# A change to a kernel

A Trainium2 kernel in raw Bass. Each change is traced through the code before it is run; then its result is given, and at the end why.

## The inputs

From the reference program:

~~~python
D_MODEL = 1024
BATCH = 1
SEQ = 512
DEPTH = 1
SB_HEADS = 8
SB_HEAD_DIM = 64
SB_WIDTH = SB_HEADS * SB_HEAD_DIM
MLA_HEADS = 8
MLA_NOPE_DIM = 64
MLA_ROPE_DIM = 32
MLA_V_DIM = 64
MLA_Q_RANK = 384
MLA_KV_RANK = 256
MLA_WIDTH = MLA_HEADS * MLA_V_DIM
MLA_QK_DIM = MLA_NOPE_DIM + MLA_ROPE_DIM
Q_BLOCK = 128
ROPE_BASE = 10000.0
EPS = 1e-6
SPLITS = (SB_WIDTH, SB_WIDTH, SB_WIDTH, SB_WIDTH,
          MLA_Q_RANK, MLA_KV_RANK, MLA_ROPE_DIM, MLA_WIDTH,
          D_MODEL, D_MODEL)
IN_WIDTH = int(sum(SPLITS))
SPLIT_POINTS = tuple(int(v) for v in np.cumsum(SPLITS)[:-1])
PLE_DIM = 256
MIX_WIDTH = D_MODEL
GDN_WIDTH = D_MODEL // 2
GDN_HEAD_DIM = 128
GDN_HEADS = GDN_WIDTH // GDN_HEAD_DIM
FOX_WIDTH = MIX_WIDTH - GDN_WIDTH
FOX_HEAD_DIM = 64
FOX_HEADS = FOX_WIDTH // FOX_HEAD_DIM
CONV_WIDTH = 4
CHUNK = 64
D_FF = -(-8 * D_MODEL // (3 * 256)) * 256
IN_SIZES = [3 * GDN_WIDTH, GDN_WIDTH, GDN_HEADS, GDN_HEADS, 3 * FOX_WIDTH, FOX_HEADS]
def setup_inputs(seed=0):
    out = dict(first_inputs(seed))
    for name, value in second_inputs(seed + 1).items():
        if name != "x":
            out[name + "_2"] = value
    return out
def setup_inputs(seed=0):
    import zlib
    import numpy as np
    out = dict(_drawn_inputs(seed))
    spreads = {}
    factors = {'b_ada': 7.882,
     'norm_gain': 8.0,
     'q_norm_gain': 8.0,
     'w_uq': 5.191,
     'kv_norm_gain': 8.0,
     'ple_norm_w_2': 3.625}
    for name, (base, spread) in spreads.items():
        noise = np.random.default_rng([zlib.crc32(name.encode()), seed]).standard_normal(out[name].shape)
        drawn = base * np.exp(spread * noise) if base else spread * noise
        out[name] = __import__('jax').numpy.asarray(drawn.astype(out[name].dtype))
    for name, factor in factors.items():
        out[name] = (out[name] * factor).astype(out[name].dtype)
    return out
~~~

## The kernel

This version passes the check below. Parts that the changes do not touch are left out, as marked.

~~~python
import math
from contextlib import ExitStack
import concourse.bass as bass
import numpy as np
from concourse import mybir
F32 = mybir.dt.float32
F32R = mybir.dt.float32r
I32 = mybir.dt.int32
BF16 = mybir.dt.bfloat16
ALU = mybir.AluOpType
ACT = mybir.ActivationFunctionType
AX = mybir.AxisListType
S = 512
D = 1024
NB = D // 128
EPS = 1e-6
NEG = -float(2 ** 100)
FFB = 22
EXPLN = "natural_log_exp_and_others"
SILU = "silu_and_others"
O_IDENT, O_NIDENT, O_ONES, O_NONES, O_TRI, O_COL = 0, 128, 256, 384, 512, 640
NCST = 648
R_MC, R_MS, R_MG = (128 * i for i in range(3))
NRC = 384
G_LM, G_LT = 0, 640
NGC = 768
V_NG, V_BA, V_AN, V_FN, V_PN, V_LN = 0, 8, 32, 40, 48, 56
V_QN, V_KN, V_GN, V_CV = 64, 67, 69, 70
V_DT, V_FB, V_AL, V_N1 = 118, 119, 120, 121
NVEC = 129
def chunks():
# ... lines 32 to 48 left out
    for j in range(FFB):
        out += [("gt", j, 8, 128), ("up", j, 8, 128)]
    for m in range(NB):
        out += [("dn", 3 * m, 8, 128), ("dn", 3 * m + 1, 8, 128), ("dn", 3 * m + 2, 6, 128)]
    out += [("pg", i, 8, 128) for i in range(8)]
    return out
def build(nc, w_all, cst_d, rc_d, gc_d, rm_d, vec_d, x_d, c_d, pos_d, ada_d, p_d, out_d, dump=None):
    PLAN = chunks()
# ... lines 57 to 61 left out
    with top:
        def sem(n):
            return top.enter_context(nc.semaphore(n))
        queue = {e: [] for e in "SGATV"}
        done = {e: sem("s_" + n) for e, n in zip("GATV", ("pool", "act", "pe", "dve"))}
        count = {e: 0 for e in "GATV"}
        def op(e, fn, *waits, inc=True):
            queue[e].append((waits, fn, inc))
            if inc:
                count[e] += 1
                return (done[e], count[e])
            return None
        def V(fn, *w): return op("V", fn, *w)
        def A(fn, *w): return op("A", fn, *w)
        def G(fn, *w): return op("G", fn, *w)
        def T(fn, *w, inc=False): return op("T", fn, *w, inc=inc)
        dsem = {}
        def DMA(name, dst, src, *w):
            if name not in dsem:
                dsem[name] = [sem("d_" + name), 0]
            d = dsem[name]
            d[1] += 16
            s = d[0]
            queue["S"].append((w, lambda e: e.dma_start(dst, src).then_inc(s, 16), False))
            return (s, d[1])
# ... lines 87 to 108 left out
        def GDMA(name, dst, src, *w):
            s = sem("d_" + name)
            queue["G"].append((w, lambda e: e.dma_start(dst, src).then_inc(s, 16), False))
            return (s, 16)
        def sb(stack, name, shape, dt=F32):
            return stack.enter_context(nc.sbuf_tensor(name, shape, dt))
        PB = [top.enter_context(nc.psum_tensor(f"pb{i}", [128, 512], F32)) for i in range(8)]
        free = [[] for _ in range(8)]
        cst = sb(top, "cst", [128, NCST])
        vec = sb(top, "vec", [128, NVEC])
        xT = sb(top, "xT", [128, NB, S])
        NRAW, NHL, LOOK = 3, 4, 2
        raw = sb(top, "raw", [128, NRAW, 1024])
# ... lines 122 to 127 left out
        rsb = sb(top, "rsb", [128, S])
        tmpf = sb(top, "tmpf", [128, 2, S])
        mod = sb(top, "mod", [128, 24])
        sc8 = sb(top, "sc8", [128, 16])
        epsc = sb(top, "epsc", [128, 5])
        t_cst = DMA("cst", cst[:, :], cst_d)
# ... lines 134 to 136 left out
        def cb(o):
            return cst[:, o:o + 128]
        def fr(ap):
            return ap.bitcast(F32)
        def vc(i, p0=0, p1=128):
            return vec[p0:p1, i:i + 1]
# ... lines 143 to 152 left out
        class Stream:
            def __init__(self):
                self.dma, self.cv, self.next = 0, 0, 0
                self.tok, self.conv = {}, {}
                self.rawfree = [[] for _ in range(NRAW)]
                self.hlfree = [[] for _ in range(NHL)]
                self.hl = 0
            def load(self, i):
                if i != self.dma or i >= len(PLAN):
                    return
                self.dma += 1
                _, _, kb, n = PLAN[i]
                r = i % NRAW
                src = w_all[OFF[i]:OFF[i] + 128 * kb * n].rearrange("(p n) -> p n", p=128)
                self.tok[i] = DMA(f"raw{r}", raw[:, r, 0:kb * n], src, *self.rawfree[r])
            def convert(self, upto):
                while self.cv < min(upto, len(PLAN)):
# ... lines 170 to 180 left out
                    src = raw[:, r, 0:w]
                    hi, lo = whi[:, h, 0:w], wlo[:, h, 0:w]
                    th = A(lambda e, a=hi, b=src: e.activation(a, b, ACT.Copy), self.tok[i], *self.hlfree[h])
                    tl = V(lambda e, a=lo, b=src, c=fr(hi): e.tensor_tensor(a, b, c, ALU.subtract),
                           th, *self.hlfree[h])
                    self.rawfree[r] = [th, tl]
                    self.load(i + NRAW)
                    self.conv[i] = (h, tl, hi.rearrange("p (k n) -> p k n", k=kb),
                                    lo.rearrange("p (k n) -> p k n", k=kb))
            def get(self, name, idx, look=LOOK):
                while PLAN[self.next][0] == "ada":
                    self.next += 1
                i = self.next
                assert PLAN[i][:2] == (name, idx), (PLAN[i], name, idx)
                self.next += 1
                self.convert(i + 1 + look)
                h, tl, hi, lo = self.conv.pop(i)
                return hi, lo, tl, h
        st = Stream()
        gate_tok = []
        def ada_gate(w, i, tw):
            t = V(lambda e: e.tensor_tensor_reduce(out=gjunk[0][:, :], in0=w, in1=gcb[0][:, :], scale=1.0, scalar=0.0,
                                                   op0=ALU.mult, op1=ALU.add, accum_out=mod[:, i:i + 1]),
                  tw, *gcb[1], *gate_tok[-1:])
            gate_tok.append(t)
            return t
        gjunk, gcb = [None], [None, []]
        def mm3(out, lh, ll, rh, rl, start, stop, *w):
            T(lambda e: e.matmul(out, lh, rl, start=start, stop=False, skip_group_check=True), *w)
            T(lambda e: e.matmul(out, ll, rh, start=False, stop=False, skip_group_check=True))
            return T(lambda e: e.matmul(out, lh, rh, start=False, stop=stop, skip_group_check=True), inc=True)
        def project(name, idx, m, bank, act, n0=0, kbs=None, start=True, stop=True, chunk=None, order=None, ktok=None):
            hi, lo, tw, slot = chunk or st.get(name, idx)
            ah, al, at_ = act
            kbs = list(kbs or range(hi.shape[1]))
            qs_ = list(order or range(len(kbs)))
            for q in qs_:
                k, first = kbs[q], q == qs_[0]
                w = [at_[k]]
                if first:
                    w += [tw] + (free[bank] if start else [])
                t = mm3(PB[bank][0:m, :], hi[:, q, n0:n0 + m], lo[:, q, n0:n0 + m], ah[:, k, :], al[:, k, :],
                        start and first, stop and q == qs_[-1], *w)
                if ktok is not None:
# ... lines 225 to 227 left out
        def group(items):
            return [(st.get(name, idx, look=0), m, bank) for name, idx, m, bank in items]
        def project_group(chs, act, order=range(8)):
# ... lines 231 to 233 left out
            for k in order:
                for (hi, lo, tw, slot), m, bank in chs:
                    w = [at_[k]] + ([tw] + free[bank] if k == order[0] else [])
                    t = mm3(PB[bank][0:m, :], hi[:, k, 0:m], lo[:, k, 0:m], ah[:, k, :], al[:, k, :],
                            k == order[0], k == order[-1], *w)
                    if k == order[-1]:
# ... lines 240 to 243 left out
        def project_nat(name, count_, kper, banks, act):
            ah, al, at_ = act
            last = count_ * kper - 1
            for c in range(count_):
                hi, lo, tw, slot = st.get(name, c)
                for q in range(kper):
                    k = c * kper + q
                    for t in range(4):
                        cs = slice(128 * t, 128 * t + 128)
                        w = [at_[k], tw] + (free[banks[t]] if k == 0 else [])
                        tok = mm3(PB[banks[t]][:, :], ah[:, k, cs], al[:, k, cs], hi[:, q, :], lo[:, q, :],
                                  k == 0, k == last, *w)
                st.hlfree[slot] = [tok]
            return tok
        def split(f, hi, lo, tf, *w):
            th = A(lambda e: e.activation(hi, f, ACT.Copy), tf, *w)
            return V(lambda e: e.tensor_tensor(lo, f, fr(hi), ALU.subtract), th, tf, *w)
        sqfree = [[], []]
        sqn = [0]
        def square_in(src, first, tsrc, *w):
            i = sqn[0] % 2
            sqn[0] += 1
            dst = ssq[:, :] if first else sq[:, i, :]
            ts = A(lambda e: e.activation(dst, src, ACT.Square), tsrc, *w, *([] if first else sqfree[i]))
            if not first:
                prev = square_in.tok
                ts = V(lambda e: e.tensor_tensor(ssq[:, :], ssq[:, :], dst, ALU.add), ts, prev)
                sqfree[i] = [ts]
            square_in.tok = ts
            return ts
        ssq_read = [[]]
        def rsqrt_rows(bank, n, eps_n, dst, tsrc, bias=0.0, src=None, *w, more=None):
            src = ssq[:, :] if src is None else src
            tm = T(lambda e: e.matmul(PB[bank][:, :], ones, src, start=True, stop=more is None), tsrc, *free[bank], inc=True)
            if more:
                tm = T(lambda e: e.matmul(PB[bank][:, :], ones, more[0], start=False, stop=True), more[1], inc=True)
            tl = A(lambda e: e.activation(dst, PB[bank][:, :], ACT.Ln, bias=eps_n, scale=1.0 / n), tm, *w)
            free[bank] = [tl]
            te = A(lambda e: e.activation(dst, dst, ACT.Exp, scale=-0.5, bias=bias), tl)
            return te, tm
        def last_square(src, tsrc):
            i = sqn[0] % 2
            sqn[0] += 1
            return (sq[:, i, :], A(lambda e: e.activation(sq[:, i, :], src, ACT.Square), tsrc, *sqfree[i])), i
        def fence():
            return [(done[e], count[e]) for e in "GATV" if count[e]]
        def norm_split(gcol, te, tok_x, hhi, hlo, hfree, rs=None, then=None):
            rs = rsb[:, :] if rs is None else rs
            toks, reads = [], []
            fb = [[], []]
            for b in range(NB):
                t = tmpf[:, b % 2, :]
                tf = V(lambda e, t=t, b=b: e.scalar_tensor_tensor(t, xT[:, b, :], gcol(b), rs, ALU.mult, ALU.mult),
                       te, tok_x[b], *fb[b % 2], *hfree)
                reads.append(tf)
                tl = split(t, hhi[:, b, :], hlo[:, b, :], tf, *hfree)
                fb[b % 2] = [tl]
                toks.append(tl)
                if b == 0 and then:
                    then()
# ... lines 304 to 310 left out
        def preload(name, *w):
            queue["A"].append((w, lambda e: e.preload_act_table_set(name), False))
        ple = nc.dram_tensor("ple_scratch", (D, S), F32, kind="Internal").ap()
        one = ExitStack()
        with one:
            zs = sb(one, "zs", [128, 8, S])
            cosk, sink = (sb(one, n, [128, S]) for n in ("cosk", "sink"))
            krs = sb(one, "krs", [96, S])
            gbt = sb(one, "gbt", [128, NB, S])
            hhi = sb(one, "hhi", [128, NB, S], F32R)
            hlo = sb(one, "hlo", [128, NB, S], F32R)
            gst = ExitStack()
            cbt = sb(gst, "cbt", [128, D])
# ... lines 324 to 328 left out
            adab = sb(pre, "adab", [128, 8, D])
# ... lines 330 to 334 left out
            t_pos = GDMA("pos", posi[:, :], pos_d.to_broadcast([128, S]))
            t_x = [DMA(f"x{b}", xT[:, b, :], x_d[b * 128:b * 128 + 128, :]) for b in range(NB)]
            t_p = DMA("p", pf[:, :, :], p_d.rearrange("(a p) n -> p a n", p=128))
            for i in range(NRAW):
                st.load(i)
            def ada_rows(n):
                return ada_d[128 * (n // 2) + 1024 * (n % 2):128 * (n // 2) + 1024 * (n % 2) + 128, :]
            t_ada = [DMA(f"ada{n}", adab[:, n, :], ada_rows(n)) for n in range(8)]
            t = G(lambda e: e.tensor_copy(ang[:, :], posi[:, :]), t_pos)
            t = G(lambda e: e.tensor_scalar(ang[:, :], ang[:, :], cst[:, O_COL:O_COL + 1], None, ALU.mult), t, t_cst)
            parts, rest = [], 2 * math.pi
            for _ in range(4):
                q = 2.0 ** (math.floor(math.log2(rest)) - 11)
                parts.append(math.floor(rest / q) * q)
                rest -= parts[-1]
            for step_ in (2048.0, 1.0):
                t = G(lambda e, s_=step_: e.tensor_scalar(rn[:, :], ang[:, :], 1 / (2 * math.pi * s_), 12582912.0,
                                                          ALU.mult, ALU.add), t)
                t = G(lambda e: e.tensor_scalar(rn[:, :], rn[:, :], 12582912.0, None, ALU.subtract), t)
                for pt in parts:
                    t = G(lambda e, k=-step_ * pt: e.tensor_scalar(rk[:, :], rn[:, :], k, None, ALU.mult), t)
                    t = G(lambda e: e.tensor_tensor(ang[:, :], ang[:, :], rk[:, :], ALU.add), t)
            lim = float(np.float32(3.1415925))
            t_ang = G(lambda e: e.tensor_scalar(ang[:, :], ang[:, :], lim, -lim, ALU.min, ALU.max), t)
            preload(EXPLN)
            for b in range(NB):
                i = b % 2
                ts = A(lambda e, b=b, i=i: e.activation(sq[:, i, :], xT[:, b, :], ACT.Square), t_x[b], *sqfree[i])
                tm = T(lambda e, b=b, i=i: e.matmul(PB[7][:, :], ones, sq[:, i, :], start=b == 0, stop=b == 7),
                       ts, t_cst, inc=True)
                sqfree[i] = [tm]
            tl = A(lambda e: e.activation(rsb[:, :], PB[7][:, :], ACT.Ln, bias=eps_c, scale=1.0 / D), tm, t_eps)
            te = A(lambda e: e.activation(rsb[:, :], rsb[:, :], ACT.Exp, scale=-0.5), tl)
            free[7] = [tl]
            t_xr = [V(lambda e, b=b: e.tensor_tensor(xT[:, b, :], xT[:, b, :], rsb[:, :], ALU.mult), te, t_x[b])
                    for b in range(NB)]
            tpl = [split(pf[:, k, :], phi[:, k, :], plo[:, k, :], t_p) for k in range(2)]
            gjunk[0], gcb[0], gcb[1] = junk, cbt, [t_c]
            t_ple = []
            for i in range(2):
                ch = st.get("pp", i, 2 - i)
                for q in range(4):
                    m = 4 * i + q
                    b = m % 4
                    tp = project(None, None, 128, b, (phi, plo, tpl), n0=128 * q, chunk=ch)
                    te = A(lambda e, m=m, b=b: e.activation(zs[:, m, :], PB[b][:, :], ACT.Copy, scale=0.5), tp, t_rc)
                    free[b] = [te]
                    t_ple.append(DMA("ple", ple[128 * m:128 * m + 128, :], zs[:, m, :], te))
            t_ple = t_ple[-1]
            t_bc = V(lambda e: e.tensor_scalar(sc8[:, 0:8], vec[:, V_BA + 8:V_BA + 16], 1.0, None, ALU.add), t_vec)
            th, fb, t_xused = [], [[], []], []
            chs = group([("sbq", 0, 128, 0)])
            for b in range(NB):
                if b == 3:
                    chs += group([("sbq", i, 128, i) for i in range(1, 4)])
                for n in (2 * b, 2 * b + 1):
                    t = V(lambda e, n=n: e.tensor_tensor_reduce(
                        out=junk[:, :], in0=adab[:, n % 8, :], in1=cbt[:, :], scale=1.0, scalar=0.0, op0=ALU.mult,
                        op1=ALU.add, accum_out=mod[:, n // 2 + 8 * (n % 2):n // 2 + 8 * (n % 2) + 1]),
                        t_ada[n], t_c, *gate_tok[-1:])
                    gate_tok.append(t)
                    if n < 8:
                        t_ada.append(DMA(f"ada{8 + n}", adab[:, n, :], ada_rows(8 + n), t))
                t1 = V(lambda e, b=b: e.tensor_tensor(mod[:, b:b + 1], mod[:, b:b + 1], vc(V_BA + b), ALU.add), t, t_vec)
                t2 = V(lambda e, b=b: e.scalar_tensor_tensor(sc8[:, b:b + 1], mod[:, 8 + b:9 + b], sc8[:, b:b + 1],
                                                             vc(V_NG + b), ALU.add, ALU.mult), t, t_bc)
                y = tmpf[:, b % 2, :]
                tf = V(lambda e, y=y, b=b: e.tensor_scalar(y, xT[:, b, :], sc8[:, b:b + 1], mod[:, b:b + 1],
                                                           ALU.mult, ALU.add), t1, t2, t_xr[b], *fb[b % 2])
                t_xused.append(tf)
                tl = split(y, hhi[:, b, :], hlo[:, b, :], tf)
                fb[b % 2] = [tl]
                th.append(tl)
            h1 = (hhi, hlo, th)
            if dump: dump("h1", [(hhi, "r")], DMA, fence, emit)
            def drain(g):
                for _ in g:
                    pass
            def step(g, n=1):
                for _ in range(n):
                    next(g, None)
            ring = [0]
            def nextbank(n=4):
                b = ring[0] % n
                ring[0] += 1
                return b
            preload(SILU)
            ts = A(lambda e: e.activation(sink[:, :], ang[:, :], ACT.Sin), t_ang, t_rc)
            tc = A(lambda e: e.activation(rn[:, :], ang[:, :], ACT.Abs), t_ang)
            t_cos = A(lambda e: e.activation(cosk[:, :], rn[:, :], ACT.Sin, scale=-1.0, bias=hpi_c), tc, t_eps)
            preload(EXPLN)
            t_rope = V(lambda e: e.tensor_scalar(sink[:, :], sink[:, :], cst[:, O_COL + 1:O_COL + 2], None, ALU.mult), ts)
            f_pre = fence()
            pre.close()
            gax = xT
            LEN = [512, 384, 256, 128]
            BK = [0, 1, 2, 1]
            BO = [0, 0, 0, 384]
            SO = [0, 512, 1024, 896]
            THIRDS = ((0, 512), (1, 512), (2, 256))
            qs = 96 ** -0.5
            SWAP = [(i + 16) % 32 for i in range(32)]
            rope_free, rope_pool = [[*fb[0], *fb[1]], [t_xr[-1]]], []
            ropes, square_reads = [0], {}
            tga, tgb, tzs, tcq = [None] * 8, [None] * 8, [None] * 8, [None] * 5
            late = {}
            def rope(bank, dst, tp, *w):
                i = ropes[0] % 2
                ropes[0] += 1
                buf = (tmpf, sq)[i]
                if i:
                    w0 = (*sqfree[0], *sqfree[1])
                else:
                    w0 = ()
                x, r0, r1 = PB[bank][64:96, :], buf[64:96, 0, :], buf[64:96, 1, :]
                t1 = V(lambda e: e.stream_shuffle(r0, x, SWAP), tp, *rope_free[i], *w0)
                t2 = V(lambda e: e.tensor_tensor(r1, x, cosk[64:96, :], ALU.mult), tp, t_cos, *rope_free[i], *w0)
                t1 = V(lambda e: e.tensor_tensor(r0, r0, sink[64:96, :], ALU.mult), t1, t_rope)
                t3 = G(lambda e: e.tensor_tensor(dst, r0, r1, ALU.add), t1, t2, *rope_pool, *w)
                rope_free[i] = [t3]
                rope_pool[:] = [t3]
                if i:
                    sqfree[0], sqfree[1] = [t3], [t3]
                return t2, t3
            def latent_norm(lo_, n_, g_, rk):
                te, tm = rsqrt_rows(6, rk, eps_c, rsb[:, :], square_in.tok, 0.0, None, *t_xr, *(late["rsb"] if lo_ else []))
                ssq_read[0] = [tm]
                for m in range(n_):
                    k = lo_ + m
                    tcq[k] = V(lambda e, k=k, g=g_ + m: e.scalar_tensor_tensor(
                        gbt[:, k, :], gbt[:, k, :], vc(g), rsb[:, :], ALU.mult, ALU.mult), te, square_reads[k])
                late["rsb"] = [tcq[lo_ + n_ - 1]]
            def filler_a():
# ... lines 468 to 477 left out
                tp = project("kr", 0, 96, 7, h1)
                t2, late["kr"] = rope(7, krs[64:96, :], tp)
                free[7] = [t2]
                yield
                latent_norm(3, 2, V_KN, 256)
# ... lines 483 to 487 left out
                for m in range(6):
                    b = 0 if m == 4 else 7
                    tp = project("ga", m, 128, b, h1)
                    tga[m] = V(lambda e, m=m, b=b: e.tensor_copy(gax[:, m, :], PB[b][:, :]), tp, t_xused[m])
                    free[b] = [tga[m]]
                    yield
                tps = [project("ga", m, 128, b, h1) for m, b in ((6, 0), (7, 3))]
                yield
                for m, b in ((6, 0), (7, 3)):
                    tga[m] = A(lambda e, m=m, b=b: e.activation(gax[:, m, :], PB[b][:, :], ACT.Copy), tps[m - 6], t_xused[m])
                    free[b] = [tga[m]]
            fa = filler_a()
            t_oa = [None] * 4
            with ExitStack() as s1:
# ... lines 502 to 514 left out
                def evac_q(m, b, tp):
                    for r in range(2):
                        te = A(lambda e, b=b, m=m, r=r: e.activation(
                            qp[64 * r:64 * r + 64, 2 * m + r, :], PB[b][64 * r:64 * r + 64, :], ACT.Copy, scale=0.125),
                            tp, *f_pre)
                        tqp.append(te)
                    free[b] = [te]
# ... lines 522 to 530 left out
                for t_ in range(4):
                    te = A(lambda e, t_=t_: e.activation(sbv[:, t_, :], PB[3 + t_][:, :], ACT.Copy), tp, *f_pre)
                    free[3 + t_] = [te]
                t_sbv = te
# ... lines 535 to 537 left out
                def sb_qk(h):
                    z = 3 * (h % 2)
                    for kb in (0, 1, 3, 2):
                        n, o = LEN[kb], BO[kb]
                        out = PB[z + BK[kb]][:, o:o + n]
                        T(lambda e, out=out, kb=kb, first=kb != 3: e.matmul(
                            out, kp[:, h // 2, 128 * kb:128 * kb + 128], qp[:, h, 128 * kb:512],
                            start=first, stop=False, skip_group_check=True), tqp[h], tz[h % 2], tkp[h // 2], *free[z + BK[kb]])
                        tqk[h] = T(lambda e, out=out: e.matmul(out[:, 0:128], identB, msB, start=False, stop=False,
                                                               skip_group_check=True), t_rc, inc=True)
                def sb_pre(h):
                    z, i = 3 * (h % 2), h % 2
                    for b, n in THIRDS:
                        t1 = V(lambda e, b=b, n=n: e.tensor_scalar(sp[:, i, 512 * b:512 * b + n], PB[z + b][:, 0:n], 40.0,
                                                                   None, ALU.min), tqk[h], *use[i])
                    t1 = A(lambda e: e.activation(sp[:, i, :], sp[:, i, :], ACT.Exp), t1)
                    t1 = A(lambda e: e.activation(sp[:, i, :], sp[:, i, :], ACT.Ln, bias=one_c), t1)
                    tln[h] = t1
                def sb_pre2(h):
                    z, i, t1 = 3 * (h % 2), h % 2, tln[h]
                    for b, n in THIRDS:
                        v = sp[:, i, 512 * b:512 * b + n]
                        t2 = V(lambda e, b=b, n=n, v=v: e.tensor_tensor(v, PB[z + b][:, 0:n], v, ALU.max), t1)
                    tmx[h] = t2
                    t3 = A(lambda e: e.activation(sph[:, :], sp[:, i, :], ACT.Copy), t2, *useh[0])
                    t4 = V(lambda e: e.tensor_tensor(spl[:, 1024:], sp[:, i, 1024:], fr(sph[:, 1024:]), ALU.subtract), t3,
                           *useh[0])
                    t3 = G(lambda e: e.tensor_tensor(spl[:, 0:896], sp[:, i, 0:896], fr(sph[:, 0:896]), ALU.subtract),
                           t3, tz[1], *rope_pool, *useh[0])
                    tsp[h] = (t3, t4)
# ... lines 568 to 590 left out
                def sb_pv(pr, tw):
                    for kb in range(4):
                        for i in range(2):
                            tk = T(lambda e, kb=kb, i=i: e.matmul(
                                PB[6][64 * i:64 * i + 64, 128 * kb:512],
                                sbv[:, kb, 128 * pr + 64 * i:128 * pr + 64 * i + 64],
                                sp[:, i, SO[kb]:SO[kb] + LEN[kb]], start=kb == 0, stop=kb == 3, skip_group_check=True),
                                *tw, t_sbv, *free[6], inc=kb == 3)
                    use[0], use[1] = [tk], [tk]
                    te = V(lambda e: e.tensor_copy(qp[:, 2 * pr, :], PB[6][:, :]), tk, tqk[2 * pr], tqk[2 * pr + 1])
                    free[6] = [te]
                    t_oa[pr] = te
# ... lines 603 to 642 left out
            step(fa)
            tcl = [split(gbt[:, k, :], chi[:, k, :], clo[:, k, :], tcq[k], *f1) for k in range(5)]
            cact = (chi, clo, tcl)
            drain(fa)
# ... lines 647 to 649 left out
            for h in range(8):
# ... lines 651 to 653 left out
                tp = project(None, None, 96, b, cact, n0=96 * (h % 3), chunk=ch)
                te = A(lambda e, h=h, b=b: e.activation(qc[0:64, h, :], PB[b][0:64, :], ACT.Copy), tp, *f1)
                t2, t3 = rope(b, qc[64:96, h, :], tp, *f1)
                free[b] = [te, t2]
                tqc.append((te, t3))
            ch = st.get("uk", 0)
            for p_ in range(4):
                b = nextbank()
                tp = project(None, None, 128, b, (chi[:, 3:5, :], clo[:, 3:5, :], tcl[3:5]), n0=128 * p_, chunk=ch)
                t1 = A(lambda e, p_=p_, b=b: e.activation(kc[0:64, 2 * p_, :], PB[b][0:64, :], ACT.Copy, scale=qs), tp, *f1)
                t2 = V(lambda e, p_=p_, b=b: e.tensor_scalar(kc[0:64, 2 * p_ + 1, :], PB[b][64:128, :], qs, None, ALU.mult),
                       tp, *f1)
                free[b] = [t1, t2]
                tkc.append((t1, t2))
            hi, lo, tw, slot = st.get("uv", 0)
            for t_ in range(4):
                cs = slice(128 * t_, 128 * t_ + 128)
                b = 3 + t_
                for k in range(2):
                    tok = mm3(PB[b][:, :], chi[:, 3 + k, cs], clo[:, 3 + k, cs], hi[:, k, :], lo[:, k, :],
                              k == 0, k == 1, tw, tcl[3 + k], *free[b])
                t_vb = A(lambda e, t_=t_, b=b: e.activation(vb[:, t_, :], PB[b][:, :], ACT.Copy), tok, *f1)
                free[b] = [t_vb]
            st.hlfree[slot] = [tok]
# ... lines 678 to 680 left out
            def filler_b():
                for m in range(8):
# ... lines 683 to 687 left out
                    if m == 2:
                        preload(SILU)
                        for k in range(8):
                            tga[k] = A(lambda e, k=k: e.activation(gax[:, k, :], gax[:, k, :], ACT.Tanh, scale=0.5), tga[k])
                        preload(EXPLN)
                    if m == 7:
                        late["gb"] = tp
                        t_oh.extend(split(zs[:, k, :], hhi[:, k, :], hlo[:, k, :], tzs[k], kt[k]) for k in range(4))
                    yield
                for i in range(4):
                    ch = st.get("wa", i)
                    for q in range(2):
                        m = 2 * i + q
                        b = 7 if m < 5 else m - 5
                        tp = project(None, None, 128, b, (hhi, hlo, t_oh), n0=128 * q, chunk=ch)
                        tga[m] = V(lambda e, m=m, b=b: e.scalar_tensor_tensor(gax[:, m, :], gax[:, m, :], 1.0, PB[b][:, :],
                                                                              ALU.add, ALU.mult), tp, tga[m])
                        free[b] = [tga[m]]
                        yield
            QB, QO = [1, 2, 1, 0], [384, 0, 0, 0]
            QN = [128, 256, 384, 512]
            PO = [896, 1024, 512, 0]
            def softmax_attention(pfx, scr, f0, q_of, k_of, tq_of, v_all, tv, combine, fill, cbias=None):
                P = sb(scr, pfx + "P", [128, 1280])
                PT = sb(scr, pfx + "PT", [128, 2, 1280])
# ... lines 713 to 716 left out
                def qk(h):
# ... lines 718 to 729 left out
                    for qi in (3, 2, 0, 1):
                        d = P[:, PO[qi]:PO[qi] + QN[qi]]
                        if cbias:
                            tm = V(lambda e, s_=src[qi], qi=qi, d=d: e.tensor_tensor_reduce(
                                out=d, in0=s_, in1=cb_[:, 0:QN[qi]], scale=1.0, scalar=-3.0e38, op0=ALU.add, op1=ALU.max,
                                accum_out=nm[:, i, qi:qi + 1]), tk, tcb, *state["P"])
                        else:
# ... lines 737 to 741 left out
                    for qi in (3, 2, 0, 1):
                        d = P[:, PO[qi]:PO[qi] + QN[qi]]
                        te = A(lambda e, s_=d if cbias else src[qi], qi=qi, d=d: e.activation(
                            d, s_, ACT.Exp, bias=nm[:, i, qi:qi + 1], accum_out=rs[:, i, qi:qi + 1]), tm2, *state["P"])
                    for b in range(3):
                        free[b] = [tm] if cbias else [te]
# ... lines 748 to 751 left out
                def turn(h):
                    toks = []
                    for kb, b, o in ((0, 3, 0), (1, 4, 0), (3, 4, 384), (2, 6, 0)):
# ... lines 755 to 762 left out
                        if kb == 3 or (cbias and kb == 0):
                            te = A(lambda e, dd=dd, ss=ss: e.activation(dd, ss, ACT.Copy), tk, *state["PT"])
                        else:
                            te = V(lambda e, dd=dd, ss=ss: e.tensor_copy(dd, ss), tk, *state["PT"])
# ... lines 767 to 770 left out
                def pv(pr, toks):
                    for kb in range(4):
                        for i in range(2):
                            tk = T(lambda e, kb=kb, i=i: e.matmul(
                                PB[5][64 * i:64 * i + 64, 128 * kb:512],
                                v_all[:, kb, 128 * pr + 64 * i:128 * pr + 64 * i + 64],
                                PT[:, i, SO[kb]:SO[kb] + LEN[kb]], start=kb == 0, stop=kb == 3, skip_group_check=True),
                                *toks, *tv, *free[5], inc=kb == 3)
                    state["PT"] = [tk]
                    free[5] = [combine(pr, 5, tk)]
# ... lines 781 to 793 left out
            def comb(pr, bank, tk):
                tzs[4 + pr] = V(lambda e: e.tensor_tensor(zs[:, 4 + pr, :], zs[:, 4 + pr, :], PB[bank][:, :], ALU.mult),
                                tk, tzs[4 + pr])
                r = tzs[4 + pr]
                if "gb" in late:
                    while late["oh"] <= pr:
                        k = 4 + late["oh"]
                        t_oh.append(split(zs[:, k, :], hhi[:, k, :], hlo[:, k, :], tzs[k], late["gb"]))
                        late["oh"] += 1
                return r
# ... lines 804 to 812 left out
            s5 = ExitStack()
            mhi = sb(s5, "mhi", [128, NB, S], F32R)
            mlo = sb(s5, "mlo", [128, NB, S], F32R)
            t_gate = V(lambda e: e.tensor_tensor(mod[:, 16:24], mod[:, 16:24], vec[:, V_BA + 16:V_BA + 24], ALU.add),
                       gate_tok[-1])
            t_gate = V(lambda e: e.tensor_scalar(mod[:, 16:24], mod[:, 16:24], 0.5, None, ALU.mult), t_gate)
            preload(SILU)
            tmg = []
            t_x = []
            for i in range(4):
                ch = st.get("wb", i)
                for q in range(2):
                    m, b = 2 * i + q, nextbank()
                    tgb[m] = A(lambda e, m=m: e.activation(gbt[:, m, :], gbt[:, m, :], ACT.Tanh, scale=0.5), tgb[m])
                    tp = project(None, None, 128, b, (hhi[:, 4:8, :], hlo[:, 4:8, :], t_oh[4:8]), n0=128 * q, chunk=ch)
                    t1 = V(lambda e, m=m, b=b: e.scalar_tensor_tensor(gbt[:, m, :], gbt[:, m, :], 1.0, PB[b][:, :],
                                                                      ALU.add, ALU.mult), tp, tgb[m])
                    free[b] = [t1]
                    t1 = V(lambda e, m=m: e.tensor_tensor(gbt[:, m, :], gbt[:, m, :], gax[:, m, :], ALU.add), t1, tga[m])
                    t_x.append(GDMA(f"xx{m}", xT[:, m, :], x_d[m * 128:m * 128 + 128, :], t1))
                    tmg.append(split(gbt[:, m, :], mhi[:, m, :], mlo[:, m, :], t1, *f2))
            if dump: dump("merged", [(gbt, "f")], DMA, fence, emit)
            ssq2 = sb(s5, "ssq2", [128, S])
            t_g12 = V(lambda e: e.tensor_tensor(sc8[:, 8:16], vec[:, V_N1:V_N1 + 8], vec[:, V_AN:V_AN + 8], ALU.mult), t_vec)
            preload(EXPLN)
            tx1 = []
            chs = [(st.get("wo", m), 128, 4 + m) for m in range(2)]
            tps = project_group(chs, (mhi, mlo, tmg))
            for m in range(8):
# ... lines 842 to 845 left out
                tx = V(lambda e, m=m, b=b: e.scalar_tensor_tensor(
                    xT[:, m, :], PB[b][:, :], mod[:, 16 + m:17 + m], xT[:, m, :], ALU.mult, ALU.add), tp, t_x[m], t_gate)
                free[b] = [tx]
                tx1.append(tx)
                tq = square_in(xT[:, m, :], m == 0, tx, *(ssq_read[0] if m == 0 else []))
                i = sqn[0] % 2
                sqn[0] += 1
                d2 = ssq2[:, :] if m == 0 else sq[:, i, :]
                tq2 = A(lambda e, m=m, d2=d2: e.activation(d2, xT[:, m, :], ACT.Square, scale=vc(V_N1 + m)), tx,
                        *(f2 if m == 0 else sqfree[i]))
                if m:
                    tq2 = V(lambda e, d2=d2: e.tensor_tensor(ssq2[:, :], ssq2[:, :], d2, ALU.add), tq2, t_pr2)
                    sqfree[i] = [tq2]
                t_pr2 = tq2
            if dump: dump("x1", [(xT, "f")], DMA, fence, emit)
            tc = V(lambda e: e.scalar_tensor_tensor(ssq2[:, :], ssq[:, :], EPS, ssq2[:, :], ALU.mult, ALU.add), tq, tq2)
            te12, tmc = rsqrt_rows(7, D, eps2_c, sq[:, 0, :], tc, 0.0, ssq2[:, :], *sqfree[0])
            tmr = T(lambda e: e.matmul(PB[6][:, :], ones, ssq[:, :], start=True, stop=True), tq, *free[6], inc=True)
# ... lines 864 to 874 left out
        hs = ExitStack()
        hhi = sb(hs, "hhi2", [128, NB, S], F32R)
        hlo = sb(hs, "hlo2", [128, NB, S], F32R)
        rmk = sb(hs, "rmk", [96, S])
        lg = sb(hs, "lg", [96, S])
# ... lines 880 to 882 left out
        t_rm = GDMA("rmk", rmk[:, :], rm_d, *f3)
        th, reads = norm_split(lambda b: sc8[:, 8 + b:9 + b], te12, [(t_g12)] * 8, hhi, hlo, f3, sq[:, 0, :],
                               lambda: chs.extend(group([("fq", 2, 128, 2)])))
        tl = A(lambda e: e.activation(rsb[:, :], PB[6][:, :], ACT.Ln, bias=eps_c, scale=1.0 / D), tmr, *late["rsb"])
        free[6] = [tl]
        t_r1 = A(lambda e: e.activation(rsb[:, :], rsb[:, :], ACT.Exp, scale=-0.5), tl)
        sqfree[0] = [reads[-1]]
        ssq_read[0] = [tmr]
        h2 = (hhi, hlo, th)
        if dump: dump("h2", [(hhi, "r")], DMA, fence, emit)
        tps = project_group(chs, h2)
        s1c = cst[0:96, O_COL + 2:O_COL + 3]
        t1 = V(lambda e: e.tensor_tensor(pr_[:, 0:1], vc(V_DT, 0, 96), vc(V_FB, 0, 96), ALU.add), t_vec, *f3)
        ta = A(lambda e: e.activation(pr_[:, 1:2], vc(V_AL, 0, 96), ACT.Exp), *f3)
        ta = V(lambda e: e.tensor_scalar(pr_[:, 1:2], pr_[:, 1:2], -1.0, None, ALU.mult), ta)
        t1 = V(lambda e: e.tensor_scalar(rowt[0:96, :], PB[3][0:96, :], pr_[:, 0:1], s1c, ALU.add, ALU.mult), t1, tps[0], *f3)
        free[3] = [t1]
        t2 = V(lambda e: e.tensor_scalar(lg[:, :], rowt[0:96, :], 40.0, None, ALU.min), t1)
        t2 = A(lambda e: e.activation(lg[:, :], lg[:, :], ACT.Exp), t2)
        t2 = A(lambda e: e.activation(lg[:, :], lg[:, :], ACT.Ln, bias=one_c[0:96, :]), t2)
# ... lines 903 to 931 left out
        def conv(m, b, tp):
            i = m % 2
            x = cbuf[:, i, :]
            te = A(lambda e: e.activation(x[:, 3:S + 3], PB[b][:, :], ACT.Copy), tp, *cfree[i], *f3)
            free[b] = [te]
            y = gq[:, m, :]
            t = V(lambda e: e.tensor_scalar(y, x[:, 3:S + 3], vc(V_CV + 4 * m + 3), None, ALU.mult), te, tz, *f3)
            for j in range(3):
                t = V(lambda e, j=j: e.scalar_tensor_tensor(y, x[:, j:S + j], vc(V_CV + 4 * m + j), y, ALU.mult, ALU.add), t)
            cfree[i] = [t]
            tgq[m] = t
        def filler_q():
            for m in range(12):
                b = 7
                tp = project("gqkv", m, 128, b, h2)
                conv(m, b, tp)
                yield
# ... lines 949 to 954 left out
        def make_q(h):
            r0, i = 64 * (h % 2), h % 2
            tqz[h] = V(lambda e: e.tensor_copy(qz[r0:r0 + 64, i, :], fqo[r0:r0 + 64, h // 2, :]), tz0, tf_[h // 2],
                       *([texq[h - 2]] if h > 1 else []))
        def make_cb(h):
            tk = T(lambda e: e.matmul(PB[6][:, :], ident[:, 64 + h:65 + h].to_broadcast([128, 128]), rowt[:, :],
                                      start=True, stop=True), t_row, t4, *free[6], inc=True)
            cbtok[h] = A(lambda e: e.activation(cbt2[:, h % 2, :], PB[6][:, :], ACT.Copy, scale=-1.0), tk, *cbias_used[h % 2])
            free[6] = [cbtok[h]]
        def cbias(what, h, tok):
            if what == "get":
                return cbt2[:, h % 2, :], cbtok[h]
            if what == "used":
                texq[h] = tok
                if h < 7:
                    make_cb(h + 1)
            if what == "done":
                cbias_used[h % 2] = [tok]
                if h < 7:
                    make_q(h + 1)
        tfo = []
        def comb2(pr, bank, tk):
            te = A(lambda e: e.activation(fqo[:, pr, :], PB[bank][:, :], ACT.Copy), tk, tqz[2 * pr], tqz[2 * pr + 1])
            tfo.append(te)
            return te
# ... lines 980 to 994 left out
        def l2_square(m):
            i = m % 2
            tsq[m] = A(lambda e: e.activation(sq[:, i, :], gq[:, m, :], ACT.Square), tgq[m], *sqfree[i])
        def l2_norm(m):
            i, b = m % 2, 4 + m % 4
            te, tm = rsqrt_rows(b, 1, eps_c, tmpf[:, i, :], tsq[m], dk_c if m < 4 else 0.0, sq[:, i, :], *l2free[i])
            sqfree[i] = [tm]
            if m < 6:
                l2_square(m + 2)
            tgq[m] = V(lambda e: e.tensor_tensor(gq[:, m, :], gq[:, m, :], tmpf[:, i, :], ALU.mult), te)
            l2free[i] = [tgq[m]]
# ... lines 1006 to 1018 left out
        NT, X, QKT = (sb(ga_, n, [128, 4, S]) for n in ("NT", "X", "QKT"))
        st2 = sb(ga_, "st2", [128, 2, S])
        vn2 = sb(ga_, "vn2", [128, 2, S])
        EE = sb(ga_, "EE", [128, 4, 8])
        rso = sb(ga_, "rso", [128, 4, 4])
        Y, KBG = (sb(gb_, n, [128, 4, S]) for n in ("Y", "KBG"))
        nat = st2[:, 1, :].rearrange("p (a b) -> p a b", a=4)
        KDEC, VBN = gq[:, 4:8, :], gq[:, 8:12, :]
        pp_, sg_ = tmpf, ssq
        U, W = X, NT
        def hh(x, h, t_):
            return x[:, h, 128 * t_:128 * t_ + 128]
        def bc4(i, h):
            return cols[:, i, :, h:h + 1].to_broadcast([128, 4, 128])
        def v3(x):
            return x.rearrange("p (a b) -> p a b", a=4)
        def c3_(o, src=None):
            src = cst if src is None else src
            return src[:, o:o + 128].rearrange("p (a b) -> p a b", a=1).to_broadcast([128, 4, 128])
        gring = [0]
        def gbank():
            gring[0] += 1
            return gring[0] % 8
        def four(b, lhs, rhs, *w, start=True, stop=True):
            for t_ in range(4):
                tk = T(lambda e, t_=t_: e.matmul(PB[b][:, 128 * t_:128 * t_ + 128], lhs(t_), rhs(t_), start=start, stop=stop,
                                                 skip_group_check=True), *w, *(free[b] if start else []), inc=True)
            return tk
        def turn4(b, src, *w):
            for t_ in range(4):
                tk = T(lambda e, t_=t_: e.transpose(PB[b][:, 128 * t_:128 * t_ + 128], src(t_), ident), *w, *free[b], inc=True)
            return tk
# ... lines 1051 to 1067 left out
            def decays(h):
                b, egb = gbank(), (rsb, ssq)[h % 2]
                tk = T(lambda e: e.matmul(PB[b][:, :], ident[:, h:h + 1].to_broadcast([128, 128]), rowt[:, :],
                                          start=True, stop=False, skip_group_check=True), t_row, t4, *free[b], inc=True)
                teg[h] = A(lambda e: e.activation(egb[:, :], PB[b][:, :], ACT.Exp), tk, *egfree[h % 2])
                tee = V(lambda e: e.tensor_copy(EE[:, h, :].rearrange("p (a b) -> p a b", b=1),
                                                egb[:, :].rearrange("p (a b) -> p a b", b=64)[:, :, 63:64]),
                        teg[h], *f4)
                tdec[h] = [b, tee]
# ... lines 1077 to 1108 left out
            def turn_v(h):
                b = gbank()
                tk = turn4(b, lambda t_: hh(gq, 8 + h, t_), tgq[8 + h])
                tvn[h] = V(lambda e: e.tensor_tensor(v3(VBN[:, h, :]), v3(PB[b][:, :]), bc4(0, h), ALU.mult), tk, t_cols)
                free[b] = [tvn[h]]
            def turn_k(h):
                b = gbank()
                tk = turn4(b, lambda t_: hh(gq, 4 + h, t_))
                tkb[h] = V(lambda e: e.tensor_tensor(v3(KBG[:, h, :]), v3(PB[b][:, :]), bc4(1, h), ALU.mult),
                           tk, t_cols, *f4)
                tkd[h] = V(lambda e: e.tensor_tensor(v3(KDEC[:, h, :]), v3(PB[b][:, :]), bc4(2, h), ALU.mult),
                           tk, t_cols)
                free[b] = [tkd[h]]
            def turn_y(h):
                b = gbank()
                tk = turn4(b, lambda t_: hh(Y, h, t_), tY[h])
                tX[h] = A(lambda e: e.activation(X[:, h, :], PB[b][:, :], ACT.Copy), tk, *f4)
                free[b] = [tX[h]]
# ... lines 1127 to 1142 left out
            def level_p(lv, h):
                b, i = gbank(), h % 2
                tk = four(b, lambda t_: hh(NT, h, t_), lambda t_: hh(X, h, t_), tnt[h], tX[h])
                tP[h] = (V(lambda e: e.tensor_tensor(v3(pp_[:, i, :]), v3(PB[b][:, :]), c3_(G_LM + 128 * lv - 128, gcst),
                                                     ALU.mult), tk, t_gc, *pfree[i]), tk)
                free[b] = [tP[h][0]]
# ... lines 1149 to 1195 left out
        hhi = sb(hs, "hhi3", [128, NB, S], F32R)
        hlo = sb(hs, "hlo3", [128, NB, S], F32R)
# ... lines 1198 to 1204 left out
        def out_norm(t_):
            b = 4 + t_ % 2
            for h in range(4):
                ts = A(lambda e, h=h: e.activation(sq[:, t_ % 2, 128 * h:128 * h + 128], PB[b][:, 128 * h:128 * h + 128],
                                                   ACT.Square, accum_out=rso[:, t_, h:h + 1]), tgo[t_], *sqfree[t_ % 2], *f5)
            sqfree[t_ % 2] = [ts]
            t1 = A(lambda e: e.activation(rso[:, t_, :], rso[:, t_, :], ACT.Ln, bias=eps_c, scale=1.0 / 128), ts)
            t1 = A(lambda e: e.activation(rso[:, t_, :], rso[:, t_, :], ACT.Exp, scale=-0.5), t1)
            tg_nat[t_] = V(lambda e: e.tensor_tensor(
                v3(VBN[:, t_, :]), v3(PB[b][:, :]), rso[:, t_, :].rearrange("p (a b) -> p a b", b=1)
                .to_broadcast([128, 4, 128]), ALU.mult), t1)
            free[b] = [tg_nat[t_]]
        def out_turn(t_):
            b = 6 + t_ % 2
            tk = turn4(b, lambda h: VBN[:, t_, 128 * h:128 * h + 128], tg_nat[t_])
            c = slice(128 * t_, 128 * t_ + 128)
            tgate.append(V(lambda e: e.scalar_tensor_tensor(gzs[:, :, c], v3(PB[b][:, :]), vc(V_GN), gzs[:, :, c],
                                                            ALU.mult, ALU.mult), tk))
            free[b] = [tgate[-1]]
# ... lines 1224 to 1272 left out
        def residual(bank, m, tp, txs):
            tx = V(lambda e: e.tensor_tensor(xT[:, m, :], xT[:, m, :], PB[bank][:, :], ALU.add), tp, txs[m])
            free[bank] = [tx]
            if m == 7:
                return tx, last_square(xT[:, m, :], tx)
            return tx, square_in(xT[:, m, :], m == 0, tx, *(ssq_read[0] if m == 0 else []))
# ... lines 1279 to 1300 left out
        hhi = sb(hs, "hhi4", [128, NB, S], F32R)
        hlo = sb(hs, "hlo4", [128, NB, S], F32R)
# ... lines 1303 to 1305 left out
        th, reads = norm_split(lambda b: vc(V_FN + b), te, tx2, hhi, hlo, f6, None,
                               lambda: chs.extend(group([("up", 1, 128, 3)])))
# ... lines 1308 to 1328 left out
        hhi = sb(pl, "hhi5", [128, NB, S], F32R)
        hlo = sb(pl, "hlo5", [128, NB, S], F32R)
# ... lines 1331 to 1348 left out
        th, reads = norm_split(lambda b: vc(V_PN + b), te, tx3, hhi, hlo, f7, None,
                               lambda: chs.extend(group([("pg", 3, 128, 3)])))
# ... lines 1351 to 1413 left out
def blocks_of(w, cols, k0=0, kb=None):
    kb = w.shape[0] // 128 - k0 if kb is None else kb
    part = w[128 * k0:128 * (k0 + kb), cols]
    return np.ascontiguousarray(part.reshape(kb, 128, -1).transpose(1, 0, 2)).reshape(-1)
# ... lines 1418 to 1477 left out
    def put(at, x):
        n = x.size // 128
        v[:, at:at + n] = x.reshape(n, 128).T
# ... lines 1481 to 1495 left out
def layout(inputs):
    a = {k: np.asarray(v) for k, v in inputs.items()}
    cst, rc, gc, rm = constants()
    return {
        "w_all": weights(a), "cst_d": cst, "rc_d": rc, "gc_d": gc, "rm_d": rm, "vec_d": vectors(a),
        "x_d": np.ascontiguousarray(a["x"][0].T), "c_d": np.ascontiguousarray(a["c"]),
        "pos_d": np.ascontiguousarray(a["positions"]),
        "ada_d": np.ascontiguousarray(a["w_ada"][0].T[0:2048]), "p_d": np.ascontiguousarray(a["p_2"][0, 0].T),
    }
def kernel(**inputs):
    import concourse.bacc as bacc
    from concourse.bass_utils import run_bass_kernel_spmd
    nc = bacc.Bacc("TRN2", target_bir_lowering=False, num_devices=1)
    arrays = layout(inputs)
    args = [nc.dram_tensor(n, x.shape, mybir.dt.from_np(x.dtype), kind="ExternalInput").ap() for n, x in arrays.items()]
    out = nc.dram_tensor("out_d", (D, S), F32, kind="ExternalOutput").ap()
    build(nc, *args, out)
    r = run_bass_kernel_spmd(nc, [arrays], core_ids=[0])
    return np.ascontiguousarray(r.results[0]["out_d"].T).reshape(1, S, D)
~~~

## The check

Each version is built for the chip and then run in the instruction-level simulator with its race detector on. The run must end, and the outputs must be finite and agree with the reference within bounds. A version can fail by a data race, a semaphore race, a deadlock, NaN or inf, wrong values, a read of memory that it has not written, or a refusal by the build. The simulator fills memory that was never written with NaN and refuses most reads of bytes that still belong to an earlier tile.

## Change 1, to the kernel above

~~~diff
--- before.py
+++ after.py
@@ -382,7 +382,11 @@
                     t_ple.append(DMA("ple", ple[128 * m:128 * m + 128, :], zs[:, m, :], te))
             t_ple = t_ple[-1]
             t_bc = V(lambda e: e.tensor_scalar(sc8[:, 0:8], vec[:, V_BA + 8:V_BA + 16], 1.0, None, ALU.add), t_vec)
-            th, fb, t_xused = [], [[], []], []
+            th, fb, t_xused, thi = [], [[], []], [], []
+            def low(b):
+                y = tmpf[:, b % 2, :]
+                th.append(V(lambda e: e.tensor_tensor(hlo[:, b, :], y, fr(hhi[:, b, :]), ALU.subtract), thi[b], t_xused[b]))
+                fb[b % 2] = [th[b]]
             chs = group([("sbq", 0, 128, 0)])
             for b in range(NB):
                 if b == 3:
@@ -399,12 +403,13 @@
                 t2 = V(lambda e, b=b: e.scalar_tensor_tensor(sc8[:, b:b + 1], mod[:, 8 + b:9 + b], sc8[:, b:b + 1],
                                                              vc(V_NG + b), ALU.add, ALU.mult), t, t_bc)
                 y = tmpf[:, b % 2, :]
-                tf = V(lambda e, y=y, b=b: e.tensor_scalar(y, xT[:, b, :], sc8[:, b:b + 1], mod[:, b:b + 1],
-                                                           ALU.mult, ALU.add), t1, t2, t_xr[b], *fb[b % 2])
+                tf = A(lambda e, y=y, b=b: e.activation(y, xT[:, b, :], ACT.Identity, scale=sc8[:, b:b + 1],
+                                                        bias=mod[:, b:b + 1]), t1, t2, t_xr[b], *fb[b % 2])
                 t_xused.append(tf)
-                tl = split(y, hhi[:, b, :], hlo[:, b, :], tf)
-                fb[b % 2] = [tl]
-                th.append(tl)
+                thi.append(A(lambda e, y=y, b=b: e.activation(hhi[:, b, :], y, ACT.Copy), tf))
+                if b:
+                    low(b - 1)
+            low(NB - 1)
             h1 = (hhi, hlo, th)
             if dump: dump("h1", [(hhi, "r")], DMA, fence, emit)
             def drain(g):
~~~

### Trace

1. The diff, hunk by hunk.
   - Hunk 1 adds the list `thi` and the function `low(b)`. That function issues a VectorE subtract of `tmpf[:, b % 2, :]` and `fr(hhi[:, b, :])` into `hlo[:, b, :]`, appends its token to `th` and sets `fb[b % 2]`.
   - Hunk 2 moves the affine that writes `y` from VectorE to ScalarE (`ACT.Identity`, `scale=sc8[:, b:b + 1]`, `bias=mod[:, b:b + 1]`).
   - It replaces `split(...)` with a ScalarE Copy into `hhi[:, b, :]`, and calls `low(b - 1)` one trip late and `low(NB - 1)` at the end. No PSUM bank, pool or new semaphore is touched.

2. Are the new operands legal? The Trainium skill's page "ScalarE: Activation LUTs" states `out = func(scale * in + bias)`, with scale and bias allowed as `[128,1]` pointers. It lists identity and copy as filler in every table set, so the EXPLN set serves. `sc8` and `mod` columns are fp32 `[128,1]`. This closes.

3. Does the two-slot rotation of `tmpf` hold?
   - Trip 0: `tf` writes slot 0 with `fb[0]` empty, and `thi[0]` waits `tf`.
   - Trip 1: slot 1 is written, then `low(0)` waits `thi[0]` and `t_xused[0]` and sets `fb[0] = [th[0]]`.
   - Trip 2: `tf` waits `th[0]` before it rewrites slot 0. That token covers the ScalarE read too, since `low(0)` waited `thi[0]`.
   - Trip 5: `tf` waits `th[3]`, made in trip 4.
   - Trip 7: it waits `th[5]`; then come `low(6)` and `low(7)`.
   The list `th` has eight entries in index order, and `fb` ends as `[th[6]]`, `[th[7]]`, which `rope_free` takes. Rotation closes.

4. Can the queues block each other? VectorE order is the two reductions of trip b, `t1`, `t2`, then `low(b - 1)`. ScalarE order is `tf(b)`, `thi[b]`. `tf(b)` waits `t1`, `t2` and `th[b-2]`, all earlier on VectorE than `low(b-1)`. `low(b-1)` waits `thi[b-1]`, earlier on ScalarE than `tf(b)`. At b = 3 the `group` call places conversions after `low(1)`; their raw loads were queued by earlier conversions, and ada DMAs wait only on reductions already placed. No cycle appears.

5. Do later writers of the inputs still wait? `gax = xT` is overwritten by `tga[m]`, which waits `t_xused[m]`, now the ScalarE token. `mod[:, b]` and `mod[:, 8 + b]` have no later writer in printed lines: the reductions cover columns 0 to 15 once, and the gate uses 16 to 23. `sc8[:, 0:8]` is likewise left alone; the later write is to `sc8[:, 8:16]`. This closes.

6. Which buffer do the new lambdas name, and when? `op` does `queue[e].append((waits, fn, inc))`, so `fn` is stored and not called. The code binds loop names as defaults throughout (`lambda e, y=y, b=b:`), as deferred calls require. The old `split(y, hhi[:, b, :], hlo[:, b, :], tf)` evaluated its slices at the call and kept them as the parameters `hi` and `lo`. The new Copy is `lambda e, y=y, b=b: e.activation(hhi[:, b, :], y, ACT.Copy)`. It binds `y` and `b`, but looks up `hhi` only when called. In `low`, `b` and `y` are locals of one call and are safe; `hlo` and `hhi` are free names of `build`.

7. Are those free names rebound? Yes, in the same function: `hhi = sb(hs, "hhi2", ...)`, then `"hhi3"`, `"hhi4"`, and `hhi = sb(pl, "hhi5", ...)`, with `hlo` alongside. `hhi` and `hlo` are therefore cells of `build`, and a call after the last assignment sees `hhi5` and `hlo5`. The body of `emit` is left out. The printed code shows one deferred queue per engine; the printed `emit` uses are arguments to optional `dump` calls, and `dump=None` by default. No printed line drains the queues before the rebinding.

8. Could the passing code show an earlier drain? Other printed uses of `hhi` pass slices or tuples: `project` takes `ah[:, k, :]` into `mm3` parameters at trace time, and `norm_split` takes `hhi` as a parameter. `t_oh` uses `split`. None depends on the late value of the name, so the old code is right under a drain at the end.

9. What happens with the late value? For b = 0 the Copy writes `hhi5[:, 0, :]`, and `low(0)` reads `hhi5[:, 0, :]` and writes `hlo5[:, 0, :]`. Yet `h1 = (hhi, hlo, th)` is a tuple built at trace time and holds the first pair. `project("kr", 0, 96, 7, h1)` makes matmuls on `ah[:, 0, :]` of the first `hhi` after waiting `th[0]`. The wait is satisfied, since the token belongs to the misdirected write. Nobody wrote the first `hhi` under that name before this read: its only other printed writers are the `t_oh` splits, much later. The same holds for k = 7 and for `hlo`.

10. Does the misdirected write also collide? `hhi5` lives in stack `pl`, whose address is reused from earlier stacks. It may fall on `zs`, whose `ple` DMA reads have no wait from the new Copy, or on `gbt` or the old `hhi`. Allocations ahead of it are partly left out, so such a race is likely but its place cannot be formed.

11. Weighing. Slot rotation, queue order and operands all hold. The deciding fault is the late lookup of `hhi` and `hlo`: the first projections are forecast to read never-written bytes, filled with NaN, on every schedule. A race from the stray writes into `hhi5` and `hlo5` is the second candidate and could be reported earlier, depending on addresses. NaN in the projections is the same fault seen one step on. The forecast is a read of memory never written; the remaining doubt is the unseen point at which `emit` drains the queues.

Verdict before the run: it reads memory that it has not written, or goes out of bounds (chance of passing: 7 in 100).

### Result

The version failed with a data race.

~~~text
RaceCondition: Single-core race (core 0)
WRITE(hlo5) without proper synchronization with prior op WRITE(adab) that updates d_ada4 to 16, but this WRITE only waited on d_ada4 >= 0. The prior op is SDMA packets on HWDGE queue of SP (qSPDynamicHW) engines 0,1,2,3,4,5,6,7,8,9,10,11,12,13,14,15 (#19 on engine 0).
Prior Instruction I-71 :  SP DMACopy out=[dt.float32@adab_set+4096:[[8192, 128], [1, 1024]]] in=[dt.float32@ada_d_set+262144:[[1024, 128], [1, 1024]]] queue=qSPDynamicHW mode=Copy oob_is_err=True cce_op=AluOpType.bypass single_packet=False ant_dge_precooked=True  update:S[d_ada4]+=16
Current Instruction I-2316 : DVE TensorTensor wait:S[s_act]>=25 out=[dt.float32r@hlo5_set:[[4096, 128], [1, 512]]] in=[dt.float32@tmpf_set:[[1024, 128], [1, 512]], dt.float32@hhi5_set:[[4096, 128], [1, 512]]] op=AluOpType.subtract  update:S[s_dve]++1
~~~

## Trying a fix

Steps 6, 7 and 10 found it: I-2316 is `low`'s subtract, naming `hlo5` and `hhi5`, and its stray write meets I-71's write of `adab` (`d_ada4`). A repair can take the `hhi` and `hlo` slices at trace time in both new operations. No other printed lambda shows the slip.

~~~diff
--- before.py
+++ after.py
@@ -385,6 +385,6 @@
             th, fb, t_xused, thi = [], [[], []], [], []
             def low(b):
-                y = tmpf[:, b % 2, :]
-                th.append(V(lambda e: e.tensor_tensor(hlo[:, b, :], y, fr(hhi[:, b, :]), ALU.subtract), thi[b], t_xused[b]))
+                y, hi, lo = tmpf[:, b % 2, :], hhi[:, b, :], hlo[:, b, :]
+                th.append(V(lambda e: e.tensor_tensor(lo, y, fr(hi), ALU.subtract), thi[b], t_xused[b]))
                 fb[b % 2] = [th[b]]
             chs = group([("sbq", 0, 128, 0)])
@@ -407,5 +407,5 @@
                                                         bias=mod[:, b:b + 1]), t1, t2, t_xr[b], *fb[b % 2])
                 t_xused.append(tf)
-                thi.append(A(lambda e, y=y, b=b: e.activation(hhi[:, b, :], y, ACT.Copy), tf))
+                thi.append(A(lambda e, y=y, hi=hhi[:, b, :]: e.activation(hi, y, ACT.Copy), tf))
                 if b:
                     low(b - 1)
~~~

Both operations now hold slices of the first `hhi` and `hlo`, the pair in `h1`, so the write into `hlo5` disappears and the projections read written bytes. Operations, waits and counts stay the same, and the slot rotation and queue order of steps 3 and 4 still hold. What remains is a left-out line that leaned on the old VectorE token in `t_xused`, or a small rounding difference of the ScalarE affine. Both weigh little. Chance of passing: 92 in 100.

The patched version passed the check.

The pass confirms the cause: with both slices taken at trace time, the stray writes and the race are gone. The patch cures the fault, adds no wait and gives up nothing of the change. The two hunks ran only together, so neither is proven alone to be enough. The forecast's worry over a left-out line that leaned on the old VectorE token did not come true. The patched version was not run on a chip.

## Why change 1 failed

The deciding rule is Python's: a free name in a lambda is looked up when the lambda is called. `op` only stores `fn`, and `build` rebinds `hhi` and `hlo` before the calls. The earlier code was protected because `split` received its slices as arguments, which fixed the buffers at trace time.

A chip would be harmed too: the first projections would read a pair that these instructions never filled, and `adab` or another live tenant could be overwritten.

The trace in hindsight. The mechanism in steps 6, 7 and 9 is right; the ranking in step 11 is wrong. It forecast the unwritten read "on every schedule" and put the race second, though it granted that the race could be reported earlier. The misdirected subtract stands ahead of the matmuls that wait for `th[0]`, so an unordered stray write can be reported before any such read. Step 9 itself cited that wait.

Step 10 named `zs`, `gbt` or the old `hhi` as possible victims and did not test `adab`, whose first eight loads are queued before this loop; the load in the message, `d_ada4`, is one of them, and the subtract of `low(0)` does not wait for it. `adab` is printed as `[128, 8, D]` in stack `pre`, 32 KiB per partition, and is refilled by DMAs in the same loop. `pre.close()` frees it before the later buffers are allocated. That made it a plain candidate, though the exact address could not be added up.

The rotation of step 3 and the queue order of step 4 hold, and the patched version keeps both.

To carry over. When operations are queued as lambdas, check that each new lambda binds its buffers at trace time if the buffer's name is reassigned before the lambda is called. A write that goes to the later buffer is to be checked against the earlier tenants of its bytes as well as for its missing result.
